# Rework of the start-up norm path: direct x tiles, squares staged in the v_tok area, broadcast rstd by one ones-matmul, full-height sample matmul, start-up DMAs spread over two queues

A Trainium2 kernel in Tile, reviewed for correctness before it was run.

## The reference

~~~python
import math
import jax, jax.numpy as jnp
from jax import lax
import numpy as np
D_MODEL = 2048
BATCH = 1
SEQ = 256
DEPTH = 2
DEC_BATCH = 8
DEC_SEQ = 8
PAST_LEN = 256
PAGE_SIZE = 128
N_MIXERS = 2
N_A_LAYERS = (DEPTH + N_MIXERS - 1) // N_MIXERS
N_B_LAYERS = DEPTH // N_MIXERS
CHUNK = 128
A_WIDTH = D_MODEL
A_GROUPS = 16
A_GROUP_DIM = A_WIDTH // A_GROUPS
N_HEADS = 16
HEAD_DIM = D_MODEL // N_HEADS
N_KV_HEADS = 4
Q_PER_KV = N_HEADS // N_KV_HEADS
IDX_HEADS = 16
IDX_DIM = 64
TOPK_MAX = 256
Q_BLOCK = 128
ROPE_THETA = 10000.0
IDX_W_SCALE = (IDX_HEADS * IDX_DIM) ** -0.5
B_Q = N_HEADS * HEAD_DIM
B_KV = N_KV_HEADS * HEAD_DIM
B_IQ = IDX_HEADS * IDX_DIM
B_PROJ = B_Q + 2 * B_KV + B_IQ + IDX_DIM + IDX_HEADS
B_SPLITS = [B_Q, B_Q + B_KV, B_Q + 2 * B_KV, B_Q + 2 * B_KV + B_IQ, B_Q + 2 * B_KV + B_IQ + IDX_DIM]
D_FF = 5632
CONV_WIDTH = 3
EPS = 1e-6
kernel_name = "hybrid_chunkgmlp_dsa_convffn_step"
def _rmsnorm(x, g):
    xf = x.astype(jnp.float32)
    y = xf * lax.rsqrt(jnp.mean(xf * xf, axis=-1, keepdims=True) + EPS)
    return (y * g.astype(jnp.float32)).astype(x.dtype)
def _rope(x, pos):
    d = x.shape[-1]
    half = d // 2
    inv = ROPE_THETA ** (-jnp.arange(half, dtype=jnp.float32) * (2.0 / d))
    ang = pos.astype(jnp.float32)[:, None] * inv[None, :]
    cos = jnp.cos(ang)[:, None, :]
    sin = jnp.sin(ang)[:, None, :]
    xf = x.astype(jnp.float32)
    x1, x2 = xf[..., :half], xf[..., half:]
    return jnp.concatenate([x1 * cos - x2 * sin, x2 * cos + x1 * sin], axis=-1).astype(x.dtype)
def _chunk_mlp(h, w_in, v_gain, w_s, b_s, w_out):
    bsz, t, _ = h.shape
    c = min(t, CHUNK)
    n = t // c
    z = jax.nn.gelu(h @ w_in)
    u, v = z[..., :A_WIDTH], z[..., A_WIDTH:]
    v = _rmsnorm(v, v_gain)
    causal = jnp.tril(jnp.ones((c, c), dtype=bool))
    ws = jnp.where(causal[None], w_s[:, :c, :c], 0).astype(v.dtype)
    vg = v.reshape(bsz, n, c, A_GROUPS, A_GROUP_DIM)
    s = jnp.einsum('gts,bnsgd->bntgd', ws, vg) + b_s[:, :c].T[:, :, None]
    s = s.reshape(bsz, t, A_WIDTH)
    return (u * s) @ w_out, v
def _dsa_project(h, pos, w_in, q_gain, k_gain):
    bsz, t, _ = h.shape
    p = h @ w_in
    q, k, v, iq, ik, iw = jnp.split(p, B_SPLITS, axis=-1)
    q = _rope(_rmsnorm(q.reshape(bsz, t, N_HEADS, HEAD_DIM), q_gain), pos)
    k = _rope(_rmsnorm(k.reshape(bsz, t, N_KV_HEADS, HEAD_DIM), k_gain), pos)
    v = v.reshape(bsz, t, N_KV_HEADS, HEAD_DIM)
    iq = _rope(iq.reshape(bsz, t, IDX_HEADS, IDX_DIM), pos)
    ik = _rope(ik[:, :, None, :], pos)[:, :, 0, :]
    iw = iw * IDX_W_SCALE
    return q, k, v, iq, ik, iw
def _index_select(iq, iw, ik, qpos, kpos, topk):
    logits = jnp.einsum('bqhd,bsd->bqsh', iq, ik, preferred_element_type=jnp.float32)
    score = jnp.einsum('bqsh,bqh->bqs', jax.nn.relu(logits), iw.astype(jnp.float32))
    admissible = kpos[None, :] <= qpos[:, None]
    score = jnp.where(admissible[None], score, -jnp.inf)
    _, sel = lax.top_k(score, topk)
    valid = sel <= qpos[None, :, None]
    return sel, valid
def _sparse_attend(q, k_sel, v_sel, valid):
    bsz, t = q.shape[:2]
    qg = q.reshape(bsz, t, N_KV_HEADS, Q_PER_KV, HEAD_DIM)
    s = jnp.einsum('btkgd,btskd->btkgs', qg, k_sel, preferred_element_type=jnp.float32) * (HEAD_DIM ** -0.5)
    s = jnp.where(valid[:, :, None, None, :], s, -jnp.inf)
    p = jax.nn.softmax(s, axis=-1).astype(v_sel.dtype)
    o = jnp.einsum('btkgs,btskd->btkgd', p, v_sel)
    return o.reshape(bsz, t, N_HEADS * HEAD_DIM)
def _dsa_prompt(h, w_in, q_gain, k_gain, w_o):
    bsz, s_len, _ = h.shape
    pos = jnp.arange(s_len, dtype=jnp.int32)
    q, k, v, iq, ik, iw = _dsa_project(h, pos, w_in, q_gain, k_gain)
    topk = min(TOPK_MAX, s_len // 4)
    bidx = jnp.arange(bsz)[:, None, None]
    def block(start):
        qpos = start + jnp.arange(Q_BLOCK, dtype=jnp.int32)
        q_b = lax.dynamic_slice_in_dim(q, start, Q_BLOCK, axis=1)
        iq_b = lax.dynamic_slice_in_dim(iq, start, Q_BLOCK, axis=1)
        iw_b = lax.dynamic_slice_in_dim(iw, start, Q_BLOCK, axis=1)
        sel, valid = _index_select(iq_b, iw_b, ik, qpos, pos, topk)
        return _sparse_attend(q_b, k[bidx, sel], v[bidx, sel], valid)
    starts = jnp.arange(0, s_len, Q_BLOCK, dtype=jnp.int32)
    o = lax.map(block, starts)
    o = jnp.moveaxis(o, 0, 1).reshape(bsz, s_len, N_HEADS * HEAD_DIM)
    return o @ w_o, k, v, ik
def _gather_rows(pool, layer, page_table, new, sel, past):
    bidx = jnp.arange(sel.shape[0])[:, None, None]
    ps = jnp.minimum(sel, past - 1)
    old = pool[layer, page_table[bidx, ps // PAGE_SIZE], ps % PAGE_SIZE]
    cur = new[bidx, jnp.clip(sel - past, 0, new.shape[1] - 1)]
    return jnp.where((sel < past)[..., None, None], old, cur)
def _dsa_sample(h, layer, cache_k, cache_v, cache_idx_k, page_table, w_in, q_gain, k_gain, w_o):
    bsz, t, _ = h.shape
    past = page_table.shape[1] * PAGE_SIZE
    pos = past + jnp.arange(t, dtype=jnp.int32)
    q, k, v, iq, ik, iw = _dsa_project(h, pos, w_in, q_gain, k_gain)
    ik_past = cache_idx_k[layer, page_table].reshape(bsz, past, IDX_DIM)
    ik_all = jnp.concatenate([ik_past, ik.astype(ik_past.dtype)], axis=1)
    kpos = jnp.arange(past + t, dtype=jnp.int32)
    topk = min(TOPK_MAX, (past + t) // 4)
    sel, valid = _index_select(iq, iw, ik_all, pos, kpos, topk)
    k_sel = _gather_rows(cache_k, layer, page_table, k, sel, past)
    v_sel = _gather_rows(cache_v, layer, page_table, v, sel, past)
    o = _sparse_attend(q, k_sel, v_sel, valid)
    return o @ w_o, k, v, ik
def _conv_ffn(h, conv_buf, w_in, conv_w, conv_b, w_out):
    t = h.shape[1]
    a = h @ w_in
    ap = jnp.concatenate([conv_buf.astype(a.dtype), a], axis=1)
    c = conv_b
    for j in range(CONV_WIDTH):
        c = c + conv_w[j] * ap[:, j:j + t]
    g, up = c[..., :D_FF], c[..., D_FF:]
    return (jax.nn.silu(g) * up) @ w_out, ap[:, t:]
def setup_inputs(seed: int = 0) -> dict:
    key = jax.random.key(seed)
    ks = jax.random.split(key, 32)
    n_pages = PAST_LEN // PAGE_SIZE
    n_used = DEC_BATCH * n_pages
    n_pool = n_used + (n_used + 3) // 4
    def nrm(k, shape, scale=1.0):
        return jax.random.normal(k, shape, jnp.float32) * scale
    def gain(k, shape):
        return 1.0 + 0.02 * jax.random.normal(k, shape, jnp.float32)
    page_table = jax.random.permutation(ks[7], n_pool)[:n_used].reshape(DEC_BATCH, n_pages).astype(jnp.int32)
    return {
        'x_prompt': nrm(ks[0], (BATCH, SEQ, D_MODEL)),
        'x_sample': nrm(ks[1], (DEC_BATCH, DEC_SEQ, D_MODEL)),
        'cache_k': nrm(ks[2], (N_B_LAYERS, n_pool, PAGE_SIZE, N_KV_HEADS, HEAD_DIM)),
        'cache_v': nrm(ks[3], (N_B_LAYERS, n_pool, PAGE_SIZE, N_KV_HEADS, HEAD_DIM)),
        'cache_idx_k': nrm(ks[4], (N_B_LAYERS, n_pool, PAGE_SIZE, IDX_DIM)),
        'state_ffn_conv': nrm(ks[5], (DEPTH, DEC_BATCH, CONV_WIDTH - 1, 2 * D_FF)),
        'page_table': page_table,
        'a_norm': gain(ks[8], (N_A_LAYERS, D_MODEL)),
        'a_w_in': nrm(ks[9], (N_A_LAYERS, D_MODEL, 2 * A_WIDTH), D_MODEL ** -0.5),
        'a_v_norm': gain(ks[10], (N_A_LAYERS, A_WIDTH)),
        'a_w_s': nrm(ks[11], (N_A_LAYERS, A_GROUPS, CHUNK, CHUNK), CHUNK ** -0.5),
        'a_b_s': gain(ks[12], (N_A_LAYERS, A_GROUPS, CHUNK)),
        'a_w_out': nrm(ks[13], (N_A_LAYERS, A_WIDTH, D_MODEL), A_WIDTH ** -0.5),
        'b_norm': gain(ks[14], (N_B_LAYERS, D_MODEL)),
        'b_w_in': nrm(ks[15], (N_B_LAYERS, D_MODEL, B_PROJ), D_MODEL ** -0.5),
        'b_q_norm': gain(ks[16], (N_B_LAYERS, HEAD_DIM)),
        'b_k_norm': gain(ks[17], (N_B_LAYERS, HEAD_DIM)),
        'b_w_o': nrm(ks[18], (N_B_LAYERS, N_HEADS * HEAD_DIM, D_MODEL), (N_HEADS * HEAD_DIM) ** -0.5),
        'f_norm': gain(ks[19], (DEPTH, D_MODEL)),
        'f_w_in': nrm(ks[20], (DEPTH, D_MODEL, 2 * D_FF), D_MODEL ** -0.5),
        'f_conv_w': nrm(ks[21], (DEPTH, CONV_WIDTH, 2 * D_FF), CONV_WIDTH ** -0.5),
        'f_conv_b': nrm(ks[22], (DEPTH, 2 * D_FF), 0.01),
        'f_w_out': nrm(ks[23], (DEPTH, D_FF, D_MODEL), D_FF ** -0.5),
    }
def reference(x_prompt, x_sample, cache_k, cache_v, cache_idx_k, state_ffn_conv, page_table,
              a_norm, a_w_in, a_v_norm, a_w_s, a_b_s, a_w_out,
              b_norm, b_w_in, b_q_norm, b_k_norm, b_w_o,
              f_norm, f_w_in, f_conv_w, f_conv_b, f_w_out):
    xp, xs = x_prompt, x_sample
    bsz, seq = xp.shape[:2]
    n_seq_pages = seq // PAGE_SIZE
    k_p, v_p, ik_p, k_s, v_s, ik_s, chunk_v_s, conv_p, conv_s = [], [], [], [], [], [], [], [], []
    for layer in range(DEPTH):
        j = layer // N_MIXERS
        if layer % N_MIXERS == 0:
            op, _ = _chunk_mlp(_rmsnorm(xp, a_norm[j]), a_w_in[j], a_v_norm[j], a_w_s[j], a_b_s[j], a_w_out[j])
            os_, vrows = _chunk_mlp(_rmsnorm(xs, a_norm[j]), a_w_in[j], a_v_norm[j], a_w_s[j], a_b_s[j], a_w_out[j])
            chunk_v_s.append(vrows)
        else:
            op, kp, vp, ikp = _dsa_prompt(_rmsnorm(xp, b_norm[j]), b_w_in[j], b_q_norm[j], b_k_norm[j], b_w_o[j])
            os_, ksn, vsn, iks = _dsa_sample(_rmsnorm(xs, b_norm[j]), j, cache_k, cache_v, cache_idx_k, page_table,
                                             b_w_in[j], b_q_norm[j], b_k_norm[j], b_w_o[j])
            k_p.append(kp.reshape(bsz, n_seq_pages, PAGE_SIZE, N_KV_HEADS, HEAD_DIM))
            v_p.append(vp.reshape(bsz, n_seq_pages, PAGE_SIZE, N_KV_HEADS, HEAD_DIM))
            ik_p.append(ikp.reshape(bsz, n_seq_pages, PAGE_SIZE, IDX_DIM))
            k_s.append(ksn)
            v_s.append(vsn)
            ik_s.append(iks)
        xp = xp + op
        xs = xs + os_
        zeros_buf = jnp.zeros((bsz, CONV_WIDTH - 1, 2 * D_FF), xp.dtype)
        fp, cp = _conv_ffn(_rmsnorm(xp, f_norm[layer]), zeros_buf, f_w_in[layer], f_conv_w[layer], f_conv_b[layer], f_w_out[layer])
        fs, cs = _conv_ffn(_rmsnorm(xs, f_norm[layer]), state_ffn_conv[layer], f_w_in[layer], f_conv_w[layer], f_conv_b[layer], f_w_out[layer])
        xp = xp + fp
        xs = xs + fs
        conv_p.append(cp)
        conv_s.append(cs)
    return (xp, xs, jnp.stack(k_p), jnp.stack(v_p), jnp.stack(ik_p), jnp.stack(k_s), jnp.stack(v_s), jnp.stack(ik_s), jnp.stack(chunk_v_s), jnp.stack(conv_p), jnp.stack(conv_s))
_drawn_inputs = setup_inputs
def setup_inputs(seed=0):
    import zlib
    import numpy as np
    out = dict(_drawn_inputs(seed))
    spreads = {}
    factors = {'a_v_norm': 2.768, 'b_q_norm': 8.0, 'b_k_norm': 2.866, 'f_conv_b': 3.21}
    for name, (base, spread) in spreads.items():
        noise = np.random.default_rng([zlib.crc32(name.encode()), seed]).standard_normal(out[name].shape)
        drawn = base * np.exp(spread * noise) if base else spread * noise
        out[name] = __import__('jax').numpy.asarray(drawn.astype(out[name].dtype))
    for name, factor in factors.items():
        out[name] = (out[name] * factor).astype(out[name].dtype)
    return out
~~~

## The kernel before

This version passed the check below.

Parts that the change does not touch are left out, as marked.

~~~python
from contextlib import ExitStack
import concourse.bass as bass
import concourse.tile as tile
from concourse import mybir
from concourse._compat import with_exitstack
F32 = mybir.dt.float32
F32R = mybir.dt.float32r
I32 = mybir.dt.int32
AF = mybir.ActivationFunctionType
ALU = mybir.AluOpType
PSUM = bass.MemoryType.PSUM
D = 2048
NK = 16
NT = 320
SEQ = 256
NS = 64
FF = 5632
NFF = 44
EPS = 1e-6
REPL = -3.3e38
FILL = -3.0e38
NEG = -1.0e30
SCALE = 128 ** -0.5
IDXW = (16 * 64) ** -0.5
TOKW = (128, 128, 64)
MAGIC = float(0x5F3759DF)
SLOT = 0.82
BACKLOG = 3.0
AHEAD = 0.3
SLACK = 0.9
STEPS = 2
LATENCY = 0.1
PE = -1
class Task:
    def __init__(self, gen, wake, urgent, t):
        self.gen, self.wake, self.first, self.pe, self.t = gen, wake, urgent, not urgent, t
class Side:
# ... lines 38 to 45 left out
    def side_bank(self):
# ... lines 47 to 49 left out
        self.banks.append(1e9)
    def add(self, gen, delay=0, urgent=False):
        self.tasks.append(Task(gen, self.slot + delay, urgent, self.cur.t if self.cur else 0.0))
    def op(self, key, t):
# ... lines 54 to 72 left out
    def ready(self, it):
        if self.full():
            return False
        if it.pe:
            return max(it.t, self.banks[0]) <= self.clock - SLACK
        return it.t <= max(self.clock, min(self.load.get(k, 0.0) for k in ("dve", "act"))) + AHEAD
    def pump(self, force=False):
        self.slot += 1
        self.clock += SLOT
        cur, self.tasks = self.tasks, []
        keep = []
        steps = 0
        for it in cur:
            if it.wake <= self.slot and (force or it.first or (self.ready(it) and not (it.pe and steps >= STEPS))):
                self.cur = it
                steps += it.pe
                try:
# ... lines 90 to 94 left out
                except StopIteration:
                    pass
                self.cur = None
                self.banks = [min(b, it.t) for b in self.banks]
            else:
                keep.append(it)
        self.tasks = keep + self.tasks
    def ensure(self, flag):
        n = 0
        while flag not in self.flags:
# ... lines 105 to 135 left out
def trunk(ctx: ExitStack, tc: tile.TileContext, i, o):
    nc = tc.nc
    S = Side()
    pe = Engine(nc.tensor, S, "pe", pe_price)
    pool = Engine(nc.gpsimd, S, "pool", pool_price)
    sp = Engine(nc.sync, S, "dma", dma_price)
    dve = Engine(nc.vector, S, "dve", dve_price)
    act = Engine(nc.scalar, S, "act", act_price)
    fix = ctx.enter_context(tc.tile_pool(name="fix", bufs=1))
    rawp = ctx.enter_context(tc.tile_pool(name="rawp", bufs=3))
    splp = ctx.enter_context(tc.tile_pool(name="splp", bufs=3))
    mmp = ctx.enter_context(tc.tile_pool(name="mmp", bufs=6, space=PSUM))
    sdp = ctx.enter_context(tc.tile_pool(name="sdp", bufs=2, space=PSUM))
    xT = fix.tile([128, NK, NT], F32, name="xT")
    hh = fix.tile([128, NK, NT], F32R, name="hh")
    hl = fix.tile([128, NK, NT], F32R, name="hl")
    rh, rl, scr = [], [], []
    shared = ExitStack()
    def ring_pool():
        shared.close()
        pool_ = shared.enter_context(tc.tile_pool(name="ring", bufs=1))
        rh[:] = [pool_.tile([128, 4, NT], F32R, name=f"rh{b}") for b in range(3)]
        rl[:] = [pool_.tile([128, 4, NT], F32R, name=f"rl{b}") for b in range(3)]
    def scratch_pool():
        shared.close()
        pool_ = shared.enter_context(tc.tile_pool(name="scratch", bufs=1))
        scr[:] = [pool_.tile([128, 7680], F32, name="scr")]
    AW = 17880
    arena = fix.tile([128, AW], F32, name="arena")
    class Carve:
        def __init__(self, off):
            self.off = off
        def __call__(self, *shape):
            n = 1
            for s in shape:
                n *= s
            a = arena[:, self.off:self.off + n]
            self.off += n
            assert self.off <= AW, self.off
            if len(shape) == 2:
                return a.rearrange("p (a b) -> p a b", b=shape[1])
            if len(shape) == 3:
                return a.rearrange("p (a b c) -> p a b c", b=shape[1], c=shape[2])
            return a
    com = Carve(0)
    ident = com(128)
    ones = com(128)
    gT = com(80)
    sqr = [com(NT) for _ in range(2)]
    acc = com(NT)
    rs = com(NT)
    dg = com(3, 128)
    sm_v, sm_y, sm_t = com(12), com(12), com(12)
    base = com.off
    def wait(flag):
        while flag not in S.flags:
            yield 0
    free = {}
    def take(key, n=1):
        f = free.setdefault(key, list(range(n)))
        while not f:
            yield 0
        return f.pop(0)
    def give(key, b):
        free[key].append(b)
    bank = {}
    def evd(ps):
        S.set(("ev", bank[id(ps)]))
    def sd():
        S.side_bank()
        return sdp.tile([128, 512], F32, name="sd")
    def copy_act(out, in_):
        act.activation(out, in_, AF.Copy)
    def rsqrt(v, y, t):
        dve.tensor_scalar(t.bitcast(I32), v.bitcast(I32), 1, None, op0=ALU.arith_shift_right)
        dve.tensor_scalar(y.bitcast(I32), t.bitcast(I32), -1.0, MAGIC, op0=ALU.mult, op1=ALU.add)
        for _ in range(3):
            dve.tensor_tensor(t, y, y, op=ALU.mult)
            dve.scalar_tensor_tensor(t, t, -0.5, v, op0=ALU.mult, op1=ALU.mult)
            dve.scalar_tensor_tensor(y, t, 1.5, y, op0=ALU.add, op1=ALU.mult)
    def tok_rstd(a, n):
        ps = sd()
        for tt in range(3):
            w = TOKW[tt]
            pe.matmul(ps[0:w, tt:tt + 1], lhsT=a[:, tt * 128:tt * 128 + w], rhs=ones[:, 0:1], start=True, stop=True)
        v = sm_v[:, 0:3]
        dve.tensor_scalar(v[:, 0:2], ps[:, 0:2], 1.0 / n, EPS, op0=ALU.mult, op1=ALU.add)
        dve.tensor_scalar(v[0:64, 2:3], ps[0:64, 2:3], 1.0 / n, EPS, op0=ALU.mult, op1=ALU.add)
        rsqrt(v, sm_y[:, 0:3], sm_t[:, 0:3])
        return sm_y[:, 0:3]
    cnt = {}
    def square_acc(key, src, a):
        k = cnt.get(key, 0)
        cnt[key] = k + 1
        if k == 0:
            act.activation(a, src, AF.Square)
            return None
        b = yield from take("sq", 2)
        act.activation(sqr[b], src, AF.Square)
        return b
    def add_acc(a, b, eng=None):
        if b is not None:
            (eng or dve).tensor_tensor(a, a, sqr[b], op=ALU.add)
            give("sq", b)
    def norm_fin(st):
        r = tok_rstd(acc, D)
        for tt in range(3):
            w = TOKW[tt]
            dve.tensor_scalar(dg[0:w, tt, 0:w], ident[0:w, 0:w], r[0:w, tt:tt + 1], None, op0=ALU.mult)
        yield PE
        ps = sd()
        for tt in range(3):
            w = TOKW[tt]
            pe.matmul(ps[:, tt * 128:tt * 128 + w], lhsT=ones[0:w, :], rhs=dg[0:w, tt, 0:w], start=True, stop=True)
        dve.tensor_copy(rs, ps[:, 0:NT])
        S.set(("rs", st))
    def norm_tile(st, f, src, wait=1):
        g = gT[:, st * 16 + f:st * 16 + f + 1]
        act.activation(hh[:, f], src, AF.Copy, scale=g)
        q = yield from square_acc(("n", st), src, acc)
        yield wait
        dve.scalar_tensor_tensor(hl[:, f], src, g, hh[:, f].bitcast(F32), op0=ALU.mult, op1=ALU.subtract)
        add_acc(acc, q, pool if st == 0 else None)
        S.set(("h", st, f))
        cnt["h", st] = cnt.get(("h", st), 0) + 1
        if cnt["h", st] == NK:
            S.add(norm_fin(st), 2)
    def resid(ps, f, nxt):
        dve.tensor_tensor(xT[:, f], ps[:, 0:NT], xT[:, f], op=ALU.add)
        evd(ps)
        if nxt is None:
            return
        yield 1
        if nxt < 4:
            yield from norm_tile(nxt, f, xT[:, f])
        else:
            yield from final(f)
    groups = []
    def group(w, k0, nk, c0, ncols, rhs, done, start=None):
        groups.append(dict(w=w, k0=k0, nk=nk, c0=c0, nc=ncols, rhs=rhs, done=done, start=start))
    def rhs_x(st):
        def f(kt):
            S.ensure(("h", st, kt))
            return hh[:, kt], hl[:, kt]
        return f
    def rhs_ring(key, blks):
        def f(kt):
            S.ensure((key, kt))
            b = blks[kt // 4]
            return rh[b][:, kt % 4], rl[b][:, kt % 4]
        return f
    def split_in(blk, j, lo=0, hi=NT):
        return rh[blk][:, j, lo:hi], rl[blk][:, j, lo:hi]
    ca = Carve(base)
    v_tok = ca(3, D)
    wsT = ca(16, 128)
    wsS = ca(16, 64)
    gbc = ca(512)
    cvo = ca(512)
    ws8 = cvo[:, 0:128].rearrange("p (g t) -> p g t", t=8)
    m8x8 = cvo[:, 128:192].rearrange("p (b t) -> p b t", t=8)
    bs_flat = ca(2048)
    bs = bs_flat.rearrange("p (g t) -> p g t", t=128)
    acc2 = ca(NT)
    zt = [ca(NT) for _ in range(3)]
    vt = [ca(NT) for _ in range(3)]
    sb = [ca(NT) for _ in range(2)]
    inn = [ca(NT) for _ in range(2)]
    def x_load(f, n):
        sp.dma_start(xT[:, f:f + n], i["xT"][:, f:f + n])
        for k in range(f, f + n):
            x_time[k] = S.load["dma"] + 2.2
    x_time = {}
    def x_tile(f):
        g = gT[:, f:f + 1]
        if f > 3:
            S.cur.t = x_time[f]
            yield 1
        act.activation(hh[:, f], xT[:, f], AF.Copy, scale=g)
        dve.scalar_tensor_tensor(hl[:, f], xT[:, f], g, hh[:, f].bitcast(F32), op0=ALU.mult, op1=ALU.subtract)
        S.set(("h", 0, f))
        yield 1
        q = yield from square_acc(("n", 0), xT[:, f], acc)
        yield 1
        add_acc(acc, q, pool)
        cnt["h", 0] = cnt.get(("h", 0), 0) + 1
        if cnt["h", 0] == NK:
            S.add(norm_fin(0), 2)
    def ws_prep():
        yield from wait(("rs", 0))
        sp.dma_start(wsT, i["a_w_sT"])
        sp.dma_start(bs_flat, i["a_b_s"].rearrange("g t -> (g t)").partition_broadcast(128))
        sp.dma_start(ws8[0:64], i["a_w_s8"])
        sp.dma_start(m8x8[0:64], i["c_m8"])
        yield 1
        pool.affine_select(out=wsT, in_=wsT, pattern=[[0, 16], [1, 128]], compare_op=ALU.is_ge, fill=0.0,
                           base=0, channel_multiplier=-1)
        for b in range(8):
            dve.tensor_tensor(wsS[0:64, :, 8 * b:8 * b + 8], ws8[0:64], m8x8[0:64, b:b + 1, :].to_broadcast([64, 16, 8]),
                              op=ALU.mult)
        yield 1
        S.set("ws")
    def v_tile(f, ps):
        yield from wait(("rs", 0))
        b = yield from take("az", 3)
        z, v = zt[b], vt[b]
        dve.tensor_tensor(z, ps[:, 0:NT], rs, op=ALU.mult)
        evd(ps)
        yield 1
        act.activation(v, z, AF.Gelu_apprx_tanh)
        q = yield from square_acc("v", v, acc2)
        yield PE
        add_acc(acc2, q)
        p2 = sd()
        for tt in range(3):
            w = TOKW[tt]
            pe.transpose(p2[0:w, tt * 128:(tt + 1) * 128], v[:, tt * 128:tt * 128 + w], ident)
        copy_act(v_tok[:, 0:2, f * 128:(f + 1) * 128], p2[:, 0:256].rearrange("p (a b) -> p a b", b=128))
        copy_act(v_tok[0:64, 2, f * 128:(f + 1) * 128], p2[0:64, 256:384])
        give("az", b)
        cnt["vd"] = cnt.get("vd", 0) + 1
        if cnt["vd"] == 16:
            S.add(v_norm(), 2)
    def v_norm():
        r = tok_rstd(acc2, D)
        yield 1
        for tt in range(3):
            w = TOKW[tt]
            for hf in range(2):
                a = v_tok[0:w, tt, hf * 1024:(hf + 1) * 1024]
                dve.tensor_scalar(a, a, r[0:w, tt:tt + 1], None, op0=ALU.mult)
            yield 1
        S.set("vtok")
        for k in range(4):
            c = slice(512 * k, 512 * k + 512)
            sp.dma_start(gbc[0:64], i["a_v_norm"][0, c].partition_broadcast(64))
            yield 1
            dve.tensor_tensor(cvo[0:64], v_tok[0:64, 2, c], gbc[0:64], op=ALU.mult)
            yield 1
            sp.dma_start(o["new_chunk_v_sample"][:, c], cvo[0:64])
            yield 1
        S.set("cv")
    def u_tile(f, ps):
        yield from wait("vtok")
        yield from wait("ws")
        b = yield from take("az", 3)
        e = yield from take("as", 2)
        z, u, s, n = zt[b], vt[b], sb[e], inn[e]
        gv = gT[:, 64 + f:65 + f]
        dve.tensor_tensor(z, ps[:, 0:NT], rs, op=ALU.mult)
        evd(ps)
        p2 = sd()
        for cch in range(2):
            pe.matmul(p2[:, cch * 128:(cch + 1) * 128], lhsT=v_tok[:, cch, f * 128:(f + 1) * 128], rhs=wsT[:, f, :],
                      start=True, stop=True)
        pe.matmul(p2[:, 256:320], lhsT=v_tok[0:64, 2, f * 128:(f + 1) * 128], rhs=wsS[0:64, f, :], start=True, stop=True)
        yield 1
        act.activation(u, z, AF.Gelu_apprx_tanh)
        dve.scalar_tensor_tensor(s[:, 0:256].rearrange("p (c t) -> p c t", t=128),
                                 p2[:, 0:256].rearrange("p (c t) -> p c t", t=128), gv,
                                 bs[:, f:f + 1, :].to_broadcast([128, 2, 128]), op0=ALU.mult, op1=ALU.add)
        dve.scalar_tensor_tensor(s[:, 256:320].rearrange("p (b t) -> p b t", t=8),
                                 p2[:, 256:320].rearrange("p (b t) -> p b t", t=8), gv,
                                 bs[:, f:f + 1, 0:8].to_broadcast([128, 8, 8]), op0=ALU.mult, op1=ALU.add)
        yield 1
        dve.tensor_tensor(n, u, s, op=ALU.mult)
        h, l = split_in(f // 4 % 3, f % 4)
        act.activation(h, n, AF.Copy)
        yield 1
        dve.tensor_tensor(l, n, h.bitcast(F32), op=ALU.subtract)
        give("az", b)
        give("as", e)
        S.set(("us", f))
    def a_start():
        S.add(ws_prep(), 2)
    for q in range(4):
        group(i["a_w_in"], 0, 16, 2048 + 512 * q, 512, rhs_x(0), lambda c, ps, q=q: v_tile(4 * q + c, ps),
# ... lines 413 to 415 left out
    def a_down(k0, nk):
        def rhs(kt):
            f = k0 + kt
            S.ensure(("us", f))
            return rh[f // 4 % 3][:, f % 4], rl[f // 4 % 3][:, f % 4]
        for q in range(4):
# ... lines 422 to 437 left out
    def f_prep(l):
        sp.dma_start(cwT, i["f_convT"][l])
        sp.dma_start(stT, i["stateT"][l])
        for a in aext:
            dve.memset(a, 0.0)
        yield 1
        S.set(("fprep", l))
    def conv_out(l):
        sp.dma_start(o["new_convT"][l], coll)
        yield 1
        S.set(("convout", l))
    def ff_tile(l, t, c, ps, blk):
        yield from wait(("rs", 1 + 2 * l))
        yield from wait(("fprep", l))
        a, cv = aext[c], cb[c]
        if ("ft", l, c) in cnt:
            yield from wait(("ft", l, cnt["ft", l, c]))
        cnt["ft", l, c] = t
        pool.tensor_copy(a[:, 258:338].rearrange("p (b t) -> p b t", t=10)[:, :, 0:2],
                         stT[:, :, t].rearrange("p (b j) -> p b j", j=2))
        dve.tensor_tensor(a[:, 2:258], ps[:, 0:256], rs[:, 0:256], op=ALU.mult)
        dve.tensor_tensor(a[:, 258:338].rearrange("p (b t) -> p b t", t=10)[:, :, 2:10],
                          ps[:, 256:320].rearrange("p (b t) -> p b t", t=8),
                          rs[:, 256:320].rearrange("p (b t) -> p b t", t=8), op=ALU.mult)
        evd(ps)
        yield 1
        act.activation(cv, a[:, 2:338], AF.Identity, scale=cwT[:, 2, t:t + 1], bias=cwT[:, 3, t:t + 1])
        pool.tensor_copy(coll[:, :, t].rearrange("p (s j) -> p s j", j=2),
                         a[:, 256:346].rearrange("p (s t) -> p s t", t=10)[:, :, 0:2])
        yield 1
# ... lines 468 to 470 left out
        if t < NFF:
            act.activation(sg[c], cv, AF.Silu)
            S.set(("ft", l, t))
            return
        t -= NFF
        b = yield from take("fin", 3)
        n = fin[b]
        dve.tensor_tensor(n[:, 0:256], sg[c][:, 0:256], cv[:, 0:256], op=ALU.mult)
# ... lines 479 to 483 left out
        h, lo = split_in(blk, c)
        act.activation(h, n, AF.Copy)
        yield 1
        dve.tensor_tensor(lo, n, h.bitcast(F32), op=ALU.subtract)
        give("fin", b)
        S.set((("ff", l), t))
        cnt["ff", l] = cnt.get(("ff", l), 0) + 1
        if cnt["ff", l] == NFF:
            S.add(conv_out(l), 2)
    def final(f):
        sp.dma_start(o["yT"][:, f], xT[:, f])
        yield 1
    def f_start(l):
        if l == 0:
            S.ensure("cv")
        S.add(f_prep(l), 3)
    def b_start():
        S.ensure(("convout", 0))
        scratch_pool()
        S.add(b_prep(), 1)
    def ffn(l):
# ... lines 505 to 510 left out
        def down(ch):
            def rhs(kt):
                S.ensure((("ff", l), 4 * ch[0] + kt))
                return rh[kt // 4][:, kt % 4], rl[kt // 4][:, kt % 4]
            nxt = (2 + 2 * l) if ch[-1] == 10 else None
# ... lines 516 to 530 left out
    V = cB(3, 512)
    MM = cB(384)
# ... lines 533 to 560 left out
    m8, m8s = cI(8), cI(8)
    def scratch(off, b, n):
        a = scr[0][:, off:off + b * n]
        return a.rearrange("p (a b) -> p a b", b=b) if n > 1 else a
    iqT = lambda k: scratch(1024 * k, 256, 4)
    iqS = lambda: scratch(2048, 64, 8)
    rlu = lambda: scratch(3584, 512, 2)
    ikcT = lambda k: scratch(4608 + 512 * k, 512, 1)
    cA = Carve(phase)
    KTs = [cA(1024) for _ in range(2)]
    Vr = cA(8, 128)
    Sx = [cA(384) for _ in range(3)]
    PT = [cA(384) for _ in range(3)]
    mx = [cA(2) for _ in range(3)]
    nb = [cA(2) for _ in range(3)]
    sme = [cA(2) for _ in range(3)]
    pages = []
    def fold(g):
        sp.dma_start(rC, i["c_rope"][:, :, 0:128])
        sp.dma_start(rS, i["c_rope"][:, :, 128:256])
        sp.dma_start(gq, g.partition_broadcast(128))
        yield 1
        dve.tensor_tensor(rC, rC, gq[:, None, :].to_broadcast([128, 3, 128]), op=ALU.mult)
        for a, b in ((0, 64), (64, 0)):
            dve.tensor_tensor(rS[:, :, a:a + 64], rS[:, :, a:a + 64], gq[:, None, b:b + 64].to_broadcast([128, 3, 64]),
                              op=ALU.mult)
    def b_prep():
        sp.dma_start(pt_sb[0:1, :].bitcast(I32), i["page_table"])
        sp.dma_start(cst, i["c_idx"])
        sp.dma_start(r64C, i["c_rope"][:, :, 256:320])
        sp.dma_start(r64S, i["c_rope"][:, :, 320:384])
        for s in ssq:
            dve.memset(s, 1.0)
        pool.memset(V[64:128, 2], 0.0)
        yield 1
        pages.extend(sp.value_load(pt_sb[0:1, j:j + 1].bitcast(I32), min_val=0, max_val=19) for j in range(16))
        S.set("bprep")
        S.add(index_cache(), 1)
        yield from fold(i["b_k_norm"][0])
        S.set("gk")
    def rope(src, y, p, n, half, C, Sn):
        d = 2 * half
        sv = src.rearrange("p (h d) -> p h d", d=d)
# ... lines 604 to 609 left out
    def to_tok(tt):
        w = TOKW[tt]
        ps = sd()
        for c in range(4):
            pe.transpose(ps[0:w, c * 128:(c + 1) * 128], tB[c][:, tt * 128:tt * 128 + w], ident)
        return ps
    def to_feat(y, tt):
        w = TOKW[tt]
        ps = sd()
        for c in range(4):
            pe.transpose(ps[:, c * 128:c * 128 + w], y[0:w, c * 128:(c + 1) * 128], ident[0:w, 0:w])
        return ps
    def b_tile(kind, gi, c, ps):
        yield from wait(("rs", 2))
        if c == 0:
            yield from take("tB")
        else:
            yield from wait(("tB", kind, gi))
        S.set(("tB", kind, gi))
        dve.tensor_tensor(tB[c], ps[:, 0:NT], rs, op=ALU.mult)
        evd(ps)
        if kind in "qk":
            yield 1
            b = yield from take("sq", 2)
            q = sqr[b]
            act.activation(q, tB[c], AF.Square)
            yield PE
            p2 = sd()
            for tt in range(3):
                w = TOKW[tt]
                pe.matmul(p2[0:w, tt:tt + 1], lhsT=q[:, tt * 128:tt * 128 + w], rhs=ones[:, 0:1], start=True, stop=True)
            s = ssq[gi % 2]
            dve.tensor_copy(s[:, c, 0:2], p2[:, 0:2])
            dve.tensor_copy(s[0:64, c, 2:3], p2[0:64, 2:3])
            give("sq", b)
        cnt["tB", kind, gi] = cnt.get(("tB", kind, gi), 0) + 1
        if cnt["tB", kind, gi] == 4:
            S.add({"iq": iq_group, "k": qk_group, "q": qk_group, "v": v_group}[kind](gi), 1)
    def iq_group(gi):
        yield from wait("bprep")
        yield from take("tok")
        for tt in range(3):
            w = TOKW[tt]
            y = yn[tt % 2]
            ps = to_tok(tt)
            if tt == 2:
                give("tB", 0)
            rope(ps[0:w, :], y, w, 8, 32, r64C[0:w, tt], r64S[0:w, tt])
            yield PE
# ... lines 659 to 665 left out
            yield 1
        give("tok", 0)
        S.set(("iq", gi))
        if gi == 1:
# ... lines 670 to 672 left out
    def v_group(gi):
        yield from take("tok")
        for tt in range(3):
            w = TOKW[tt]
            ps = to_tok(tt)
            if tt == 2:
                give("tB", 0)
            copy_act(V[0:w, tt], ps[0:w, :])
            yield 1
            sp.dma_start(o["new_v_sample"] if tt == 2 else o["new_v_prompt"][tt * 128:(tt + 1) * 128], V[0:w, tt])
        give("tok", 0)
        S.set("v")
    def qk_group(gi):
        isk = gi < 0
        yield from wait("gk" if isk else "gq")
        if gi > 1:
            yield from wait((("o", gi - 2), 0))
        yield from take("tok")
        v = ssq[gi % 2].rearrange("p a b -> p (a b)")
        dve.tensor_scalar(v, v, 1.0 / 128, EPS, op0=ALU.mult, op1=ALU.add)
        r = rq.rearrange("p a b -> p (a b)")
        rsqrt(v, r, rqt)
# ... lines 695 to 729 left out
    def ik_tile(c, ps):
        yield from wait(("rs", 2))
        yield from wait("bprep")
        z = ikT
# ... lines 734 to 855 left out
    def attn_prompt(gi, g):
# ... lines 857 to 869 left out
        for j, c in enumerate((slice(0, 128), slice(128, 384))):
            act.activation(s[:, c], s[:, c], AF.Exp, bias=n[:, j:j + 1], scale=SCALE, accum_out=e[:, j:j + 1])
        yield 1
        dve.reciprocal(e, e)
# ... lines 874 to 877 left out
        for j in range(3):
            pe.transpose(ps[:, j * 128:(j + 1) * 128], s[:, j * 128:(j + 1) * 128], ident)
        copy_act(pt, ps[:, 0:384])
        yield PE
        yield from wait("v")
        ps = sd()
        vc = slice(gi * 128, gi * 128 + 128)
        pe.matmul(ps[:, 0:256], lhsT=V[:, 0, vc], rhs=pt[:, 0:256], start=True, stop=False)
        pe.matmul(ps[:, 128:256], lhsT=V[:, 1, vc], rhs=pt[:, 256:384], start=False, stop=True)
        h, l = split_in(gi % 3, g, 0, 256)
        act.activation(h, ps[:, 0:256], AF.Copy)
        dve.tensor_tensor(l, ps[:, 0:256], h.bitcast(F32), op=ALU.subtract)
        give("attn", b)
        done_o(gi)
    def done_o(gi):
        cnt["o", gi] = cnt.get(("o", gi), 0) + 1
        if cnt["o", gi] == 6:
            for j in range(4):
                S.set((("o", gi), j))
    def attn_sample(gi, hf):
        vc = slice(gi * 128, gi * 128 + 128)
        kb = yield from take("KT", 2)
        KT = KTs[kb]
        for j in range(8):
            sp.dma_start(KT[:, j * 128:(j + 1) * 128], i["cache_kT"][bass.ds(pages[8 * hf + j], 1), vc, :].rearrange("a d t -> (a d) t"))
        yield from take("Vr")
        t = S.cur.t
        for j in range(8):
            sp.dma_start(Vr[:, j], i["cache_v"][bass.ds(pages[8 * hf + j], 1), :, vc].rearrange("a p d -> (a p) d"))
        tv, S.cur.t = S.cur.t, t
        yield from wait(("q", gi))
        b = yield from take("attn", 3)
        yield PE
        pool.memset(Sx[b][:, NT:384], 0.0)
        s, pt, m, n, e = Sx[b][:, 0:NT], PT[b], mx[b][:, 0:1], nb[b][:, 0:1], sme[b][:, 0:1]
        q = qS[gi % 2][:, hf]
        ps = sd()
        for c in range(4):
            pe.matmul(ps[32 * c:32 * c + 32, 0:256], lhsT=q[:, 32 * c:32 * c + 32], rhs=KT[:, c * 256:(c + 1) * 256],
                      start=True, stop=True)
        pe.matmul(ps[:, 256:320], lhsT=q, rhs=kT[:, gi, 256:320], start=True, stop=True)
        give("KT", kb)
        dve.tensor_tensor_reduce(out=s, in0=ps[:, 0:NT], in1=Mrep[:, hf], scale=1.0, scalar=FILL, op0=ALU.add, op1=ALU.max,
                                 accum_out=m)
        dve.tensor_scalar(n, m, -SCALE, None, op0=ALU.mult)
        yield 1
        act.activation(s, s, AF.Exp, bias=n, scale=SCALE, accum_out=e)
        yield 1
        dve.reciprocal(e, e)
# ... lines 927 to 929 left out
        for j in range(3):
            pe.transpose(ps[:, j * 128:(j + 1) * 128], Sx[b][:, j * 128:(j + 1) * 128], ident)
        copy_act(pt, ps[:, 0:384])
        S.cur.t = max(S.cur.t, tv)
        yield PE
        yield from wait("v")
        ps = sd()
        pe.matmul(ps[:, 0:128], lhsT=pt[:, 256:384], rhs=V[:, 2, vc], start=True, stop=False)
        for pg in range(2):
            for c in range(4):
                pe.matmul(ps[32 * c:32 * c + 32, 0:128], lhsT=pt[:, pg * 128 + 32 * c:pg * 128 + 32 * c + 32],
                          rhs=Vr[:, 2 * c + pg], start=False, stop=(pg == 1))
        give("Vr", 0)
        ot = pt[:, 0:128]
        copy_act(ot, ps[:, 0:128])
        yield PE
        ps = sd()
        pe.transpose(ps[:, 0:128], ot, ident)
        pv = ps[:, 0:128].rearrange("p (b g t) -> p g b t", g=4, t=8)
        h = rh[gi % 3][:, :, 256 + 32 * hf:288 + 32 * hf].rearrange("p g (b t) -> p g b t", t=8)
        l = rl[gi % 3][:, :, 256 + 32 * hf:288 + 32 * hf].rearrange("p g (b t) -> p g b t", t=8)
        act.activation(h, pv, AF.Copy)
        dve.tensor_tensor(l, pv, h.bitcast(F32), op=ALU.subtract)
        give("attn", b)
        done_o(gi)
    W = i["b_w_in"]
    group(W, 0, 16, 3072, 512, rhs_x(2), lambda c, ps: b_tile("iq", 0, c, ps), start=b_start)
    group(W, 0, 16, 4048, 128, rhs_x(2), ik_tile)
    group(W, 0, 16, 3584, 512, rhs_x(2), lambda c, ps: b_tile("iq", 1, c, ps))
    group(W, 0, 16, 2048, 512, rhs_x(2), lambda c, ps: b_tile("k", -1, c, ps))
    group(W, 0, 16, 2560, 512, rhs_x(2), lambda c, ps: b_tile("v", 0, c, ps))
    def qg(gi):
        group(W, 0, 16, 512 * gi, 512, rhs_x(2), lambda c, ps: b_tile("q", gi, c, ps))
    def og(gi):
        for q in range(4):
            group(i["b_w_o"], 4 * gi, 4, 512 * q, 512, rhs_ring(("o", gi), (gi % 3,)),
                  lambda c, ps, q=q: resid(ps, 4 * q + c, 3 if gi == 3 else None))
    for f, a in ((qg, 0), (qg, 1), (qg, 2), (og, 0), (qg, 3), (og, 1), (og, 2), (og, 3)):
        f(a)
    ffn(1)
    units, halves = [], []
    for gi, g in enumerate(groups):
        ku = 2048 // g["nc"]
        for u in range(0, g["nk"], ku):
            units.append((gi, u, ku))
            for j in range(2):
                halves.append((gi, u, ku, j, len(units) - 1))
    raw, spl = {}, {}
    def dma(n, cuts=None):
        if n >= len(units):
            return
        gi, u, ku = units[n]
        cuts = cuts or ((0, ku),)
        g = groups[gi]
        if n not in raw:
            raw[n] = rawp.tile([128, 2048], F32, name="raw")
        r0 = (g["k0"] + u) * 128
        dst = raw[n].rearrange("p (k c) -> p k c", c=g["nc"])
        for a, b in cuts:
            sp.dma_start(dst[:, a:b], g["w"][r0 + a * 128:r0 + b * 128, g["c0"]:g["c0"] + g["nc"]].rearrange("(k p) c -> p k c", p=128))
    def split(n):
        if n >= len(halves):
            return
        j, un = halves[n][3:]
        h = splp.tile([128, 1024], F32R, name="wh")
        l = splp.tile([128, 1024], F32R, name="wl")
        nc_ = groups[halves[n][0]]["nc"]
        src = raw[un].rearrange("p (k c) -> p k c", c=nc_)
        if un == 0:
            src = src[:, 2 * j:2 * j + 2, :]
        elif nc_ == 512:
            src = src[:, :, 256 * j:256 * j + 256]
        else:
            src = src[:, 8 * j:8 * j + 8, :]
        w = src.shape[2]
        h = h.rearrange("p (k c) -> p k c", c=w)
        l = l.rearrange("p (k c) -> p k c", c=w)
        S.cur = Task(None, 0, True, 0.0)
        if un == 0:
            for k in range(2):
                S.ensure(("h", 0, 2 * j + k))
                act.activation(h[:, k], src[:, k], AF.Copy)
                dve.tensor_tensor(l[:, k], src[:, k], h[:, k].bitcast(F32), op=ALU.subtract)
        else:
            act.activation(h, src, AF.Copy)
            dve.tensor_tensor(l, src, h.bitcast(F32), op=ALU.subtract)
        S.cur = None
        spl[n] = (h, l)
        if j == 1:
            raw.pop(un)
            dma(un + 3)
    ring_pool()
    pool.memset(ones, 1.0)
    sp.dma_start(gT, i["gT"])
    x_load(0, 1)
    dma(0, ((0, 1),))
    x_load(1, 1)
    dma(0, ((1, 2),))
    x_load(2, 2)
    dma(0, ((2, 3),))
    dma(0, ((3, 4),))
    x_load(4, 4)
    dma(1)
    x_load(8, 4)
    dma(2)
    x_load(12, 4)
    sp.dma_start(ident, i["c_ident"])
    dve.memset(sm_v, 1.0)
    act.activation(sm_y[:, 0:1], ones[:, 0:1], AF.Gelu_apprx_tanh)
    ps = sd()
    for _ in range(5):
        pe.matmul(ps[:, 0:128], lhsT=ones, rhs=ones, start=True, stop=True)
    for f in range(16):
        S.add(x_tile(f))
    split(0)
    split(1)
    nbank = 0
    for n, (gi, u, ku, j, un) in enumerate(halves):
        g = groups[gi]
        split(n + 2)
        if u == 0 and j == 0:
            if g["start"]:
                g["start"]()
            g["ps"] = [None] * (g["nc"] // 128)
        h, l = spl.pop(n)
        if un == 0:
            todo = [(c, c, kk, 2 * j + kk) for kk in range(2) for c in range(4)]
        elif g["nc"] == 512:
            todo = [(2 * j + e, e, kk, u + kk) for e in range(2) for kk in range(4)]
        else:
            todo = [(0, 0, kk, u + 8 * j + kk) for kk in range(8)]
        for m, (c, e, kk, kt) in enumerate(todo):
            if kt == 0:
                if nbank >= 6:
                    S.ensure(("ev", nbank - 6))
                g["ps"][c] = mmp.tile([128, 512], F32, name="mm")
                bank[id(g["ps"][c])] = nbank
                nbank += 1
            xh, xl = g["rhs"](kt)
            wh = h[:, kk, e * 128:e * 128 + 128]
            wl = l[:, kk, e * 128:e * 128 + 128]
            out = g["ps"][c][:, 0:NT]
# ... lines 1072 to 1075 left out
            if last:
                S.add(g["done"](c, g["ps"][c]), urgent=True)
            if m % 2:
                S.pump()
# ... lines 1080 to 1110 left out
def kernel(**inputs):
# ... lines 1112 to 1115 left out
    a = {
        "xT": np.concatenate([v["x_prompt"].reshape(SEQ, D), v["x_sample"].reshape(NS, D)]).reshape(NT, NK, 128).transpose(2, 1, 0),
        "cache_kT": v["cache_k"].reshape(-1, 128, 512).transpose(0, 2, 1),
        "cache_v": v["cache_v"].reshape(-1, 128, 512),
        "cache_ikT": np.tile(v["cache_idx_k"].reshape(-1, 128, 64).transpose(0, 2, 1), (1, 2, 1)),
        "stateT": v["state_ffn_conv"].reshape(2, 16, 88, 128).transpose(0, 3, 1, 2),
        "page_table": v["page_table"].reshape(1, 16),
        "gT": np.concatenate([v["a_norm"], v["f_norm"][0:1], v["b_norm"], v["f_norm"][1:2], v["a_v_norm"]]).reshape(80, 128).T,
        "a_w_in": v["a_w_in"][0],
        "a_v_norm": v["a_v_norm"],
        "a_w_sT": v["a_w_s"][0].transpose(2, 0, 1),
        "a_w_s8": np.tile(v["a_w_s"][0][:, 0:8, 0:8].transpose(2, 0, 1), (8, 1, 1)),
# ... lines 1128 to 1139 left out
    outs = {
        "yT": (128, NK, NT),
        "new_k_prompt": (SEQ, 512),
        "new_v_prompt": (SEQ, 512),
# ... lines 1144 to 1151 left out
    ins = {k: nc.dram_tensor(k, x.shape, mybir.dt.from_np(x.dtype), kind="ExternalInput").ap() for k, x in a.items()}
    res = {k: nc.dram_tensor("out_" + k, s, F32, kind="ExternalOutput").ap() for k, s in outs.items()}
# ... lines 1154 to 1174 left out
~~~

## The change

The change shortens the start of the kernel and the tail of every RMSNorm that `norm_fin` finishes. `norm_fin` gets the token sums already broadcast over partitions from one ones-matmul over `acc`, then runs the Newton rsqrt in place on a [128, 320] row, which removes the diagonal buffer `dg` and the second matmul. The x tiles are issued directly in consumption order, and their squares are taken four tiles at a time in the still idle `v_tok` area. The sample spatial matmul uses all 128 partitions with zero padding, some early loads move to the Activation queue, and the rope fold waits longer for its DMAs.

~~~diff
--- before.py
+++ after.py
@@ -183,9 +183,8 @@
     gT = com(80)
     sqr = [com(NT) for _ in range(2)]
     acc = com(NT)
     rs = com(NT)
-    dg = com(3, 128)
     sm_v, sm_y, sm_t = com(12), com(12), com(12)
     base = com.off
     def wait(flag):
         while flag not in S.flags:
@@ -237,18 +236,22 @@
         if b is not None:
             (eng or dve).tensor_tensor(a, a, sqr[b], op=ALU.add)
             give("sq", b)
     def norm_fin(st):
-        r = tok_rstd(acc, D)
-        for tt in range(3):
-            w = TOKW[tt]
-            dve.tensor_scalar(dg[0:w, tt, 0:w], ident[0:w, 0:w], r[0:w, tt:tt + 1], None, op0=ALU.mult)
+        b = yield from take("sq", 2)
+        t = sqr[b]
         yield PE
         ps = sd()
-        for tt in range(3):
-            w = TOKW[tt]
-            pe.matmul(ps[:, tt * 128:tt * 128 + w], lhsT=ones[0:w, :], rhs=dg[0:w, tt, 0:w], start=True, stop=True)
-        dve.tensor_copy(rs, ps[:, 0:NT])
+        pe.matmul(ps[:, 0:NT], lhsT=ones, rhs=acc, start=True, stop=True)
+        dve.tensor_scalar(acc, ps[:, 0:NT], 1.0 / D, EPS, op0=ALU.mult, op1=ALU.add)
+        dve.tensor_scalar(t.bitcast(I32), acc.bitcast(I32), 1, None, op0=ALU.arith_shift_right)
+        dve.tensor_scalar(rs.bitcast(I32), t.bitcast(I32), -1.0, MAGIC, op0=ALU.mult, op1=ALU.add)
+        for _ in range(3):
+            yield 1
+            dve.tensor_tensor(t, rs, rs, op=ALU.mult)
+            dve.scalar_tensor_tensor(t, t, -0.5, acc, op0=ALU.mult, op1=ALU.mult)
+            dve.scalar_tensor_tensor(rs, t, 1.5, rs, op0=ALU.add, op1=ALU.mult)
+        give("sq", b)
         S.set(("rs", st))
     def norm_tile(st, f, src, wait=1):
         g = gT[:, st * 16 + f:st * 16 + f + 1]
         act.activation(hh[:, f], src, AF.Copy, scale=g)
@@ -302,28 +305,27 @@
     sb = [ca(NT) for _ in range(2)]
     inn = [ca(NT) for _ in range(2)]
     def x_load(f, n):
         sp.dma_start(xT[:, f:f + n], i["xT"][:, f:f + n])
-        for k in range(f, f + n):
-            x_time[k] = S.load["dma"] + 2.2
-    x_time = {}
+    xs = v_tok.rearrange("p a b -> p (a b)")
+    xq = [xs[:, 4 * NT * k:4 * NT * (k + 1)] for k in range(2)]
     def x_tile(f):
         g = gT[:, f:f + 1]
-        if f > 3:
-            S.cur.t = x_time[f]
-            yield 1
         act.activation(hh[:, f], xT[:, f], AF.Copy, scale=g)
         dve.scalar_tensor_tensor(hl[:, f], xT[:, f], g, hh[:, f].bitcast(F32), op0=ALU.mult, op1=ALU.subtract)
         S.set(("h", 0, f))
-        yield 1
-        q = yield from square_acc(("n", 0), xT[:, f], acc)
-        yield 1
-        add_acc(acc, q, pool)
-        cnt["h", 0] = cnt.get(("h", 0), 0) + 1
-        if cnt["h", 0] == NK:
-            S.add(norm_fin(0), 2)
+    def x_square(k):
+        act.activation(xq[k > 0], xT[:, 4 * k:4 * k + 4].rearrange("p a b -> p (a b)"), AF.Square)
+        if k:
+            dve.tensor_tensor(xq[0], xq[0], xq[1], op=ALU.add)
+        if k == 3:
+            dve.tensor_tensor(xq[0][:, 0:2 * NT], xq[0][:, 0:2 * NT], xq[0][:, 2 * NT:4 * NT], op=ALU.add)
+            dve.tensor_tensor(acc, xq[0][:, 0:NT], xq[0][:, NT:2 * NT], op=ALU.add)
+            S.add(norm_fin(0), urgent=True)
     def ws_prep():
         yield from wait(("rs", 0))
+        pool.memset(v_tok[64:128, 2, :], 0.0)
+        pool.memset(wsS[64:128], 0.0)
         sp.dma_start(wsT, i["a_w_sT"])
         sp.dma_start(bs_flat, i["a_b_s"].rearrange("g t -> (g t)").partition_broadcast(128))
         sp.dma_start(ws8[0:64], i["a_w_s8"])
         sp.dma_start(m8x8[0:64], i["c_m8"])
@@ -387,9 +389,9 @@
         p2 = sd()
         for cch in range(2):
             pe.matmul(p2[:, cch * 128:(cch + 1) * 128], lhsT=v_tok[:, cch, f * 128:(f + 1) * 128], rhs=wsT[:, f, :],
                       start=True, stop=True)
-        pe.matmul(p2[:, 256:320], lhsT=v_tok[0:64, 2, f * 128:(f + 1) * 128], rhs=wsS[0:64, f, :], start=True, stop=True)
+        pe.matmul(p2[:, 256:320], lhsT=v_tok[:, 2, f * 128:(f + 1) * 128], rhs=wsS[:, f, :], start=True, stop=True)
         yield 1
         act.activation(u, z, AF.Gelu_apprx_tanh)
         dve.scalar_tensor_tensor(s[:, 0:256].rearrange("p (c t) -> p c t", t=128),
                                  p2[:, 0:256].rearrange("p (c t) -> p c t", t=128), gv,
@@ -578,9 +580,9 @@
     def fold(g):
         sp.dma_start(rC, i["c_rope"][:, :, 0:128])
         sp.dma_start(rS, i["c_rope"][:, :, 128:256])
         sp.dma_start(gq, g.partition_broadcast(128))
-        yield 1
+        yield 16
         dve.tensor_tensor(rC, rC, gq[:, None, :].to_broadcast([128, 3, 128]), op=ALU.mult)
         for a, b in ((0, 64), (64, 0)):
             dve.tensor_tensor(rS[:, :, a:a + 64], rS[:, :, a:a + 64], gq[:, None, b:b + 64].to_broadcast([128, 3, 64]),
                               op=ALU.mult)
@@ -974,9 +976,9 @@
             units.append((gi, u, ku))
             for j in range(2):
                 halves.append((gi, u, ku, j, len(units) - 1))
     raw, spl = {}, {}
-    def dma(n, cuts=None):
+    def dma(n, cuts=None, eng=None):
         if n >= len(units):
             return
         gi, u, ku = units[n]
         cuts = cuts or ((0, ku),)
@@ -985,9 +987,9 @@
             raw[n] = rawp.tile([128, 2048], F32, name="raw")
         r0 = (g["k0"] + u) * 128
         dst = raw[n].rearrange("p (k c) -> p k c", c=g["nc"])
         for a, b in cuts:
-            sp.dma_start(dst[:, a:b], g["w"][r0 + a * 128:r0 + b * 128, g["c0"]:g["c0"] + g["nc"]].rearrange("(k p) c -> p k c", p=128))
+            (eng or sp).dma_start(dst[:, a:b], g["w"][r0 + a * 128:r0 + b * 128, g["c0"]:g["c0"] + g["nc"]].rearrange("(k p) c -> p k c", p=128))
     def split(n):
         if n >= len(halves):
             return
         j, un = halves[n][3:]
@@ -1006,9 +1008,9 @@
         l = l.rearrange("p (k c) -> p k c", c=w)
         S.cur = Task(None, 0, True, 0.0)
         if un == 0:
             for k in range(2):
-                S.ensure(("h", 0, 2 * j + k))
+                x_tile(2 * j + k)
                 act.activation(h[:, k], src[:, k], AF.Copy)
                 dve.tensor_tensor(l[:, k], src[:, k], h[:, k].bitcast(F32), op=ALU.subtract)
         else:
             act.activation(h, src, AF.Copy)
@@ -1019,15 +1021,15 @@
             raw.pop(un)
             dma(un + 3)
     ring_pool()
     pool.memset(ones, 1.0)
-    sp.dma_start(gT, i["gT"])
+    act.dma_start(gT, i["gT"])
     x_load(0, 1)
     dma(0, ((0, 1),))
+    dma(0, ((1, 2),), act)
     x_load(1, 1)
-    dma(0, ((1, 2),))
+    dma(0, ((2, 3),))
     x_load(2, 2)
-    dma(0, ((2, 3),))
     dma(0, ((3, 4),))
     x_load(4, 4)
     dma(1)
     x_load(8, 4)
@@ -1036,18 +1038,21 @@
     sp.dma_start(ident, i["c_ident"])
     dve.memset(sm_v, 1.0)
     act.activation(sm_y[:, 0:1], ones[:, 0:1], AF.Gelu_apprx_tanh)
     ps = sd()
-    for _ in range(5):
+    for _ in range(10):
         pe.matmul(ps[:, 0:128], lhsT=ones, rhs=ones, start=True, stop=True)
-    for f in range(16):
-        S.add(x_tile(f))
     split(0)
     split(1)
     nbank = 0
     for n, (gi, u, ku, j, un) in enumerate(halves):
         g = groups[gi]
+        if n in (0, 2, 4):
+            for f in range(2 * n + 4, 2 * n + 8):
+                x_tile(f)
         split(n + 2)
+        if n in (1, 3, 5, 7):
+            x_square(n // 2)
         if u == 0 and j == 0:
             if g["start"]:
                 g["start"]()
             g["ps"] = [None] * (g["nc"] // 128)
~~~

## The check

The check is the build for the chip, then a run in the instruction-level simulator with its race detector on. The run must end, and the outputs must be finite and agree with the reference within bounds. The ways it can end:

A. it passes
B. a data race: two accesses to the same memory (SBUF, PSUM or DRAM) that nothing orders, a PSUM bank conflict among them
C. a semaphore race: a wait that different increments can meet, or an increment or clear that is not ordered with a wait and can change what the wait sees
D. deadlock or hang: instructions wait on each other for ever, whether the build finds the cycle, the simulator stops, or the run times out
E. NaN or inf turns up in an output or on the way
F. wrong values: finite, but they differ from the reference by more than the check allows
G. a read of memory that was never written or still holds another tile's data, or an access out of bounds
H. the build refuses the kernel: no space, an operand or instruction that the hardware rules do not allow, or a check of the builder such as low-precision accumulation
I. the chip stops the program with an error

## The review, before the run

**Order of the x tiles (worked out).** `rhs_x(0)` needs `("h", 0, kt)` before each matmul.
- `split(0)` and `split(1)` now call `x_tile(2 * j + k)`, giving tiles 0–3. Unit 0 uses exactly those in halves 0 and 1.
- `for f in range(2 * n + 4, 2 * n + 8)` gives 4–7 at n=0, 8–11 at n=2 and 12–15 at n=4.
- Units 1, 2 and 3 are halves 2/3, 4/5 and 6/7, and consume kt 4–7, 8–11 and 12–15. Each tile is issued once and before its use.
- Every `x_load` is traced ahead of `split(1)`, which issues `dma(3)`. The SP queue therefore cannot hold an x load behind a wait for a raw slot.

**Squares.** `x_square(n // 2)` runs at n=1, 3, 5, 7 with k=0..3, covering tiles 0–15 once each.
- `xq` is two pieces of 1280 columns, so it uses columns 0–2559 of `v_tok`'s 6144.
- The fold 1280 → 640 → 320 lands in `acc`. The in-place add has identical output and first-input patterns.
- The `xq` columns of `v_tok` are next written by `v_tile`, after `wait(("rs", 0))`, so in trace order it follows the last read of `xq`. Tile orders the accesses through the arena.

**norm_fin.** `lhsT=ones` of [128,128] against `acc` gives the partition sum on all 128 rows.
- 320 fp32 columns fit one bank, and all 320 are written before the read.
- `acc` is overwritten only after the matmul, through the dependency on `ps`.
- The generator now yields inside the Newton steps, so `acc`, `rs` and `sqr[b]` are live across slots. `sqr[b]` is held by `take("sq", 2)`.
- The next `acc` writer is `norm_tile` of the next stage. It needs results that themselves waited for `("rs", st)`.
- Old `rs` readers (`v_tile`, `u_tile`, `ff_tile`, `b_tile`, `ik_tile`) are all traced before the residual tiles that complete the next norm.
- `norm_fin` holds a `sq` slot but waits for nothing else. The tile tasks that could hold one wait for `rs` first, or have given it back when the count reaches `NK`. No cycle is found.

**Banks at start-up.** Group 0 opens banks 0–3 and group 1 reaches bank 6 at half 9. There `S.ensure(("ev", 0))` needs `rs` 0. `norm_fin(0)` was queued at n=7, so pumping can reach it. PSUM stays at 6+2 banks.

**Sample matmul.** It now reads rows 64–127 of `v_tok[:, 2]` and `wsS`. Both are zeroed in `ws_prep`, and `u_tile` waits for `"ws"`. Columns 4096–6143 do not meet `xq`. `v_tile` and `v_norm` touch only rows 0–63 there, so zero times zero is added.

**Arena shift.** Dropping `dg` lowers `base` by 384 words. The shown phase-A carve starts from it, so its offsets only move down, and the `AW` assertion gets easier. `sm_v` is still preset to 1.0 for the remaining `tok_rstd(acc2, D)`.

**Fold delay.** `yield 16` leaves `rC`, `rS` and `gq` loaded but unscaled for longer. Users wait for `"gk"` or `"gq"`, and `iq_group` uses `r64C`/`r64S`. Pumping advances the slot count, so the wake time arrives.

**DMA.** Pieces 0–3 of unit 0 are all loaded into one raw tile, one of them from the Activation queue. The Trainium skill's page "DMA: Bandwidth & Descriptors" allows plain copies from that queue, and Tile supplies the waits.

**Numerics.** The rsqrt formula and three Newton steps are unchanged. Only the fp32 summation order moves, around 1e-7 relative, so a changed top-k choice is unlikely.

**Least trust.** The omitted helper code deserves it. `act.dma_start` goes through `act_price`, and `x_tile` now calls `S.set` with `S.cur` None. `S.add` guards for None explicitly, and start-up already issued act and dve instructions with no current task. `wait` tests only membership in `S.flags`. A leftover use of `dg` in unseen lines would stop the build.

Chances: A 86%, B 2%, C 1%, D 3%, E 1%, F 3%, G 1%, H 3%, I 0%.

Forecast: A

## The result

The version passed the check. It also gave the right result on a Trainium2 chip.

## Which parts matter

Each of these was run through the same check:

- the change without its part at lines 187 to 250 (from `dg = com(3, 128)`) of the kernel before: passed the check
- the change without its part at lines 391 to 582 (from `pe.matmul(p2[:, 256:320], lhsT=v_tok[0:64, 2, f * 128:(f + 1) * 128], `) of the kernel before: passed the check

## Why

The result is a pass, and it also held on a Trainium2 chip. The arguments below come from reading the code. Two runs with a part left out bear on them and are named where they do.

**x tiles before their matmuls.** `rhs_x` calls `S.ensure(("h", st, kt))`, so a tile must be traced before the matmul that reads it.
- `split(0)` and `split(1)` trace tiles 0–3.
- The loop over `range(2 * n + 4, 2 * n + 8)` gives 4–7 at n=0, 8–11 at n=2 and 12–15 at n=4.
- Halves 2/3, 4/5 and 6/7 consume those same tiles.

Leaving n=0 out of that loop would leave tiles 4–7 untraced, and `S.ensure` at half 2 would wait on a flag that no queued task sets (not run).

**Squares in `v_tok`.** `xq` takes columns 0–2559, two pieces of 4 × 320. The last reader is the fold into `acc` at n=7, in `x_square(3)`. The next writers of those columns are the copies in `v_tile`, behind `yield from wait(("rs", 0))`. That flag is set at the end of `norm_fin(0)`, which is queued only after the fold. The code order is therefore right, and Tile turns it into waits. Without that `wait`, `v_tile` would be traced to read `rs` before `norm_fin(0)`, queued only at n=7, writes it (not run).

**In-place Newton in `norm_fin`.** One matmul with `lhsT=ones` puts the token sum on all 128 rows, so `rs` needs no second broadcast. The buffers `acc`, `rs` and `sqr[b]` now live across `yield 1`. Three things protect them:
- `take("sq", 2)` reserves the scratch.
- Stage-keyed flags are set only after the loop, by `S.set(("rs", st))`.
- The next stage's first write of `acc`, in `square_acc`, comes after work that waited for that flag.

Setting the flag before the loop would let `v_tile` multiply by an unfinished guess, giving finite wrong values (not run).

The old `rs` is overwritten by the first guess. This is safe because its readers are traced before the residual tiles that complete the next norm. The version that keeps the old `dg` form, with its two rounds of matmuls, beside the rest of the change also passed. So the new square staging does not depend on the new `norm_fin`.

**Slots for `sq`.** The x tiles no longer take one. `v_tile` and `b_tile` take theirs only after `rs`, and `norm_tile` gives its own back before the count reaches `NK`. In the code shown, `norm_fin` therefore finds a free slot.

**Full-height sample matmul.** Rows 64–127 of `v_tok[:, 2]` and `wsS` are now contracted. No phase-A code shown writes real data there, so the two memsets in `ws_prep` are what make them zero. `u_tile` reads them after `wait("ws")`. Zeroing only one operand would not be enough, since the matmul would then make a read of memory that was never written in the other (not run). The version that leaves out this matmul and the longer fold delay passed, so the 64-row form is also correct in the new setting and the memsets are then merely unused.

**Start-up banks.** Group 0 opens banks 0–3 at n=0, and group 1 opens 4 and 5 at n=8. At n=9 it calls `S.ensure(("ev", 0))`. `norm_fin(0)` was queued at n=7, so pumping can finish it, after which the waiting `v_tile` for bank 0 can read it and free it through `evd`.

**Not settled.** No run removed the start-up part (direct tiles, staged squares, Activation-queue loads) by itself. Nothing shown gives the time gained. Several helpers are omitted, and their safety is inferred from the pass.

## On a chip

The chip run is shown to have given the right result, so a right result there has been seen for the inputs that were run. What stays open is speed. The Trainium skill's page "DMA: Bandwidth & Descriptors" says that DMAs from several issuing engines run on the same 16 DMA engines, so moving loads to the Activation queue saves only issue time, and no timing is shown.

## The review in hindsight

The forecast was right. The deciding steps were the concrete counts: which half consumes which x tile, the 2560 columns of `xq` against the zeroed columns 4096–6143, and bank 0 being needed back only at half 9 with `norm_fin(0)` queued at n=7. The review also closed the uninitialised-read suspicion by naming both memsets and the `"ws"` wait.

One statement is loose: "`x_tile` now calls `S.set` with `S.cur` None". That holds for the calls in the main loop. The calls inside `split` run with `S.cur = Task(None, 0, True, 0.0)`. It did not affect the conclusion.

## What to carry to other kernels

When idle memory is borrowed as scratch, find the flag that the real owner waits on and check that it is set only after the last scratch read is traced. When a matmul is widened to more partitions, check that the new rows of both operands are written and that their products are zero, because the simulator fills unwritten memory with NaN and any other leftover product is added to the result. When a short computation is split by yields, list every buffer that stays live across them and check that its ready flag comes after the last step.
